# A change to a kernel

A Trainium2 kernel in raw Bass. Each change is traced through the code before it is run; then its result is given, and at the end why.

## The inputs

From the reference program:

~~~python
D_MODEL = 1024
BATCH = 1
SEQ = 256
DEPTH = 2
GRID_W = 64
CTX_LEN = 256
Q_BLOCK = 128
ROPE_BASE = 10000.0
EPS = 1e-6
MLA_HEADS = 8
MLA_NOPE = 64
MLA_ROPE = 32
MLA_QK = MLA_NOPE + MLA_ROPE
MLA_V = 64
MLA_Q_RANK = 384
MLA_KV_RANK = 256
GQA_HEADS = 8
GQA_KV_HEADS = 2
GQA_GROUP = GQA_HEADS // GQA_KV_HEADS
GQA_DIM = 64
FOUR_GROUPS = 4
FOUR_GROUP_DIM = 128
FOUR_WIDTH = FOUR_GROUPS * FOUR_GROUP_DIM
D_FF = 2816
CONV_W = 3
N_BRANCH = 3
KV_COLS = MLA_KV_RANK + MLA_ROPE + 2 * GQA_KV_HEADS * GQA_DIM
Q_COLS = MLA_Q_RANK + GQA_HEADS * GQA_DIM
FOUR_START = KV_COLS + Q_COLS
GATE_START = FOUR_START + FOUR_WIDTH
IN_COLS = GATE_START + N_BRANCH * D_MODEL
N_MIXERS = 3
D_HEAD = 64
ROT_DIM = D_HEAD // 4
ROPE_THETA = 500000.0
PLE_DIM = 256
RMS_EPS = 1e-6
NEG_INF = -1e30
N_NORMS = 8
A_PAIRS = ((128, 1), (512, 4), (2048, 16))
A_HEADS = 8
A_BLOCK = 64
B_HEADS = 16
B_KV_HEADS = 4
B_RADIUS = 128
B_BLOCK = 128
C_HEADS = 16
NA_ROWS = 8
NA_COLS = 16
NA_QC = 16
def setup_inputs(seed=0):
    out = dict(first_inputs(seed))
    for name, value in second_inputs(seed + 1).items():
        if name != "x":
            out[name + "_2"] = value
    return out
def setup_inputs(seed=0):
    import zlib
    import numpy as np
    out = dict(_drawn_inputs(seed))
    spreads = {}
    factors = {'g_norm1': 8.0,
     'g_norm2': 5.304,
     'g_cq': 8.0,
     'g_ckv': 8.0,
     'g_qn_mla': 8.0,
     'g_kn_mla': 8.0,
     'g_qn_gqa': 8.0,
     'g_kn_gqa': 8.0,
     'conv_b': 6.952,
     'b_sink_2': 8.0,
     'norm_g_2': 8.0}
    for name, (base, spread) in spreads.items():
        noise = np.random.default_rng([zlib.crc32(name.encode()), seed]).standard_normal(out[name].shape)
        drawn = base * np.exp(spread * noise) if base else spread * noise
        out[name] = __import__('jax').numpy.asarray(drawn.astype(out[name].dtype))
    for name, factor in factors.items():
        out[name] = (out[name] * factor).astype(out[name].dtype)
    return out
~~~

## The kernel

This version passes the check below. Parts that the changes do not touch are left out, as marked.

~~~python
from contextlib import ExitStack
import numpy as np
import concourse.bass as bass
from concourse import mybir
F32 = mybir.dt.float32
F32R = mybir.dt.float32r
ALU = mybir.AluOpType
ACT = mybir.ActivationFunctionType
AX_X = mybir.AxisListType.X
P = 128
T = 256
NT = T // P
# ... lines 13 to 17 left out
T_COS = T // 2 + 1
MLA_H, NOPE, ROPE, MLA_V = 8, 64, 32, 64
QK = NOPE + ROPE
Q_RANK, KV_RANK = 384, 256
GQA_H, GQA_KV, DH = 8, 2, 64
# ... lines 23 to 27 left out
C_VG = C_KG + GQA_KV * DH
C_CQ = C_VG + GQA_KV * DH
C_QG = C_CQ + Q_RANK
C_F = C_QG + GQA_H * DH
# ... lines 32 to 35 left out
A_G, A_H = 3, 8
A_PAIRS = ((128, 1), (512, 4), (2048, 16))
B_H, B_KV = 16, 4
B_RADIUS = 128
ROT = DH // 4
NEG = -1e30
# ... lines 42 to 47 stand in the diff
CTX, LAT = 0, 1
def offsets(parts):
    out, at = {}, 0
    for name, n in parts:
# ... lines 52 to 60 left out
ROW_PARTS = [("sink", B_H)]
for _l in range(DEPTH):
    ROW_PARTS += [(f"kn{_l}", QK), (f"qn{_l}", QK), (f"kg{_l}", DH), (f"qg{_l}", DH)]
ROWS, N_ROWS = offsets(ROW_PARTS)
CONSTS, N_CONSTS = offsets([("ident", P), ("cs", NT * T), ("cd", FD), ("sd", FD),
                            ("cm", NT * ROPE // 2), ("sm", NT * ROPE // 2), ("cg", NT * DH // 2), ("sg", NT * DH // 2),
# ... lines 67 to 69 left out
A_KEYS = T + (A_G - 1) * P
# ... lines 71 to 76 left out
COUNTS = ("n", "u", "x", "tk", "rq", "rr", "a", "v", "pn", "sa", "sd", "sq", "nt", "ng")
class Stage:
    def __init__(self, kind, counts, before, l=None, s=None, which=None, splits=None, full=None, kc=None, units=None,
                 w=None, conv=None, name=None, heads=None, chunks=None, part=None, j=None, half=None, dup=None, wide=None, blocks=None, pad=None, mod=None):
        self.kind, self.counts = kind, counts
        self.l, self.s, self.which, self.splits, self.full, self.kc, self.units = l, s, which, splits, full, kc, units
        self.w, self.conv, self.name, self.heads, self.chunks, self.part = w, conv, name, heads, chunks, part
        self.j, self.half, self.dup, self.wide, self.blocks, self.pad, self.mod = j, half, dup, wide, blocks, pad, mod
        (self.n, self.u, self.x, self.tk, self.rq, self.rr, self.a, self.v, self.pn, self.sa, self.sd,
         self.sq, self.nt, self.ng) = (before[k] for k in COUNTS)
def plan():
    out = []
    def add(kind, n=0, u=0, x=0, tk=0, rq=0, rr=0, a=0, v=0, pn=0, sa=0, sd=0, sq=0, nt=0, ng=0, **args):
        out.append((kind, dict(n=n, u=u, x=x, tk=tk, rq=rq, rr=rr, a=a, v=v, pn=pn, sa=sa, sd=sd, sq=sq, nt=nt, ng=ng), args))
    def gemm(kind, units, kc, **args):
        add(kind, n=units * len(slot_shapes(kc)), u=units, kc=kc, units=units, **args)
    def attend(name, heads, blocks, s, mod=None):
        used = sum(c["u"] for _, c, _ in out) + 1
        pad = (1 - used) % PAIRS
        add("attn", u=1 + pad, a=heads, tk=heads * blocks * 2 * P // SN, sa=heads // 2, name=name, s=s,
            heads=heads, blocks=blocks, pad=pad, mod=mod)
    add("mod", u=1, mod=(0, 0, 4, ()))
    for l in range(DEPTH):
        for s in (CTX, LAT):
# ... lines 101 to 132 left out
            if full:
# ... lines 134 to 137 left out
                out[-1][1]["rr"] = out[-1][1]["sa"] = 4
# ... lines 139 to 148 left out
    def gained(l, j, half):
        add("post", rq=2, rr=2 * NT, l=l, j=j, half=half)
# ... lines 151 to 157 left out
    out[-1][1]["rr"] = 2 * NT
    for l in range(DEPTH):
        ffn(l, 0)
        normed(l, 2)
        if l == 0:
            gemm("qkv", 3 * A_G * A_H * DH // SN, KD, w=("a_wqkv_2", 0))
            add("rope2", rr=2, heads=2 * A_G * A_H, dup=0)
            add("qkt", tk=A_G * A_H // 2, dup=0)
            attend("a", A_H, A_KEYS // P, LAT)
            gemm("wo2", 2, 4, w=("a_wo_2", 0), l=l, j=3, half=1.0)
        else:
            gemm("qkv", (B_H + 2 * B_KV) * DH // SN, KD, w=("b_wqkv_2", 0))
            add("rope2", rr=4, heads=B_H + B_KV, dup=1)
            add("qkt", tk=B_H // 4 + B_KV // 2, dup=1)
            attend("b", B_H, NT, LAT)
# ... lines 173 to 182 left out
    stages, before = [], dict.fromkeys(COUNTS, 0)
    for kind, counts, args in out:
        stages.append(Stage(kind, counts, before, **args))
        before = {k: before[k] + counts[k] for k in COUNTS}
    return stages, before
def head_pairs(st):
    if st.name == "own":
        return [("mla", c, c) for c in range(MLA_H // 2)] + [("gqa", c, MLA_H // 2 + c) for c in range(GQA_H // 2)]
    return [(st.name, c, c) for c in range(st.heads // 2)]
# ... lines 192 to 197 stand in the diff
    return 2 * c if c < 4 else c + 4 if c < 8 else 2 * (c - 8) + 1
def slot_shapes(kc):
    shapes = [min(SK, kc - k) for k in range(0, kc, SK)]
# ... lines 201 to 205 left out
    if st.kind not in ("gates", "up") or st.units < 2 * PAIRS:
# ... lines 207 to 212 left out
def rounds(st, j, i, h, ring, lead=0):
    per = len(slot_shapes(st.kc))
    return i * (PAIRS * per // ring) + ((st.n + lead + j * per + h) // ring + 1)
def over_units(eng, st, body, chain=None, steps=0):
# ... lines 217 to 234 left out
def at(x, n=1):
    return slice(x, x + n) if isinstance(x, int) else bass.ds(x, n)
# ... lines 237 to 242 left out
def wait_transposed(eng, tr_free, q):
    for b in range(2):
        wait_count(eng, tr_free[b], (q + 1 - b) // 2)
# ... lines 246 to 253 left out
STAGES, TOTAL = plan()
def build(nc, dram, out):
    with ExitStack() as ctx:
        def sem(name):
            return ctx.enter_context(nc.semaphore(name))
        def sb(name, shape):
            return ctx.enter_context(nc.sbuf_tensor(name, shape, F32))
        raw = sb("raw", [P, RAW, SK, SN])
        resid = [sb("resid_ctx", [P, NT, D]), sb("resid_lat", [P, NT, D])]
        consts = sb("consts", [P, N_CONSTS])
        cols = sb("cols", [P, N_COLS])
        rows = sb("rows", [P, N_ROWS])
        ones = sb("ones", [P, P])
# ... lines 267 to 273 stand in the diff
        mhalf = sb("mhalf", [P, 16])
        nmx = sb("nmx", [P, 8])
        den = sb("den", [P, 16])
        rden = sb("rden", [P, 16])
        cbuf = sb("cbuf", [P, 2, 2, T])
        sil = sb("sil", [P, 2, T])
        fprod = sb("fprod", [P, 2, T])
        spectra = sb("spectra", [P, 2, T])
        def region(size, tensors):
            made = []
            for name, offset, shape, dt in tensors:
                with ExitStack() as lay:
                    if offset:
                        lay.enter_context(nc.sbuf_tensor(f"before_{name}", [P, offset], F32))
                    made.append(lay.enter_context(nc.sbuf_tensor(name, shape, dt)))
            sb(f"region_{tensors[0][0]}", [P, size])
# ... lines 290 to 303 left out
        pp = sb("pp", [P, 3072])
# ... lines 305 to 307 left out
        sizes = [("qkv", NT * C_GATE), ("qT", MLA_H * T), ("qgT", GQA_H // 2 * T), ("gT", 24 * T), ("kT", MLA_H * 2 * T),
                 ("kgT", GQA_KV * 2 * T), ("v", 2 * NT * MLA_H * MLA_V), ("vg", 2 * NT * GQA_KV * DH)]
        o1, n1 = offsets(sizes)
        W_A, W_B = 3 * A_G * A_H * DH, (B_H + 2 * B_KV) * DH
        sizes = [("qkv", NT * W_A), ("qT", 12 * T), ("kT", 12 * T), ("sm", 4 * 513), ("mask", N_MASK + N_ORDER), ("pT", DEPTH * 2 * T)]
        o2, n2 = offsets(sizes)
        (qkv1, qT1, qgT, gT, kT1, kgT, v1, vg, oThi1, oTlo1, fThi1, fTlo1,
         qkvA, qkvB, kdupB, sgate, sgained, qT2, kT2, sm, mask, order, pT, phi, plo, oThi2, oTlo2, fThi2, fTlo2) = region(max(n1, n2), [
# ... lines 316 to 322 left out
             ("b1_vg", o1["vg"], [P, 2 * NT, GQA_KV, DH], F32),
# ... lines 324 to 329 left out
             ("b2_kdup", 8192, [P, NT, B_KV, 2, DH], F32),
# ... lines 331 to 338 left out
             ("b2_phi", 2048, [P, 2, T], F32R),
             ("b2_plo", 2048 + 2 * T, [P, 2, T], F32R),
             ("b2_ohi", 0, [P, KD, T], F32R),
# ... lines 342 to 347 stand in the diff
        diag = {2: pp[:, 2 * KD * P:3 * KD * P], 5: xn[:, 0, :]}
        kdup1 = sil.reshape([P, 2 * T])[:, :].rearrange("p (t k e d) -> p t k e d", t=NT, e=2, d=DH)
        scratch = cbuf.reshape([P, 4 * T])
# ... lines 351 to 355 left out
        ident = const("ident", P)
# ... lines 357 to 365 left out
        S = ctx.enter_context(nc.psum_tensor("S", [P, 4 * SN], F32))
# ... lines 367 to 377 left out
        tr_free = [sem("tr0_free"), sem("tr1_free")]
# ... lines 379 to 396 left out
        rows_ready = sem("rows_ready")
# ... lines 398 to 506 left out
        def split_weights(st, j, i, k, on_slot, which=None):
            per = len(slot_shapes(st.kc))
            for h in which or range(per):
                n0 = st.n + LEAD + j * per + h
# ... lines 511 to 515 left out
        def over_chunks(eng, st, split, before, between, after, chain=None, steps=0):
# ... lines 517 to 530 left out
        def loaded(n):
            if not isinstance(n, int):
                return slice(0, SK), slice(0, SN)
            st = [z for z in STAGES if z.counts["n"] and z.n <= n][-1]
# ... lines 535 to 541 left out
            return slice(0, shapes[h]), slice(0, width)
        def hi_part(act, n0, n, raw_round, split_round):
            z, w = loaded(n)
            act.wait_ge(slot_full[n0 % RAW], raw_round * 32)
            wait_count(act, bank_done[1], n + (1 - SPLIT))
            act.copy(whi[:, n0 % SPLIT, z, w], raw[:, n0 % RAW, z, w]).then_inc(hi_done, 1)
        def lo_part(eng, n0, n, raw_round, split_round):
            eng.wait_ge(hi_done, n + 1)
            z, w = loaded(n)
            eng.tensor_tensor(wlo[:, n0 % SPLIT, z, w], raw[:, n0 % RAW, z, w], whi[:, n0 % SPLIT, z, w].bitcast(F32), ALU.subtract)\
               .then_inc(lo_done[n0 % SPLIT], 1)
# ... lines 553 to 556 left out
        def operand(st):
# ... lines 558 to 561 left out
            if st.kind == "four2" or st.kind == "attn" and st.name == "own":
# ... lines 563 to 568 left out
        def pick(q, outs):
            srcs = [TB[q % 2][0:dst.shape[0], n * T:(n + 1) * T] for n, (dst, _, _) in enumerate(outs)]
            return [(src, dst, sc, bi) for src, (dst, sc, bi) in zip(srcs, outs)]
        def turned(st):
            outs = []
            if st.kind == "ctrans":
                outs = [(unsplit[:, c, :], col(f"gc{st.l}", c), None) for c in range(5 if st.full else 2)]
            elif st.kind == "gqat":
                keys = slice(st.s * T, (st.s + 1) * T)
                outs = [(kgT[:, g, keys], None, None) for g in range(GQA_KV)]
                if st.full:
                    outs += [(qgT[:, c, :], None, None) for c in range(GQA_H // 2)]
            elif st.kind == "mlat":
                keys = slice(st.s * T, (st.s + 1) * T)
                outs = [(kT1[:, h, keys], None, None) for h in range(MLA_H)]
# ... lines 584 to 594 stand in the diff
            nb, t = st.blocks, s % 2
            per = SN // P
            return [(q, [(TB[q % 2][:, :].rearrange("p (c n) -> p c n", c=per),
                          to[:, n * per:(n + 1) * per, t * P:(t + 1) * P], None, None)])
                    for n, q in enumerate(turn_banks(st, s))]
        def before(st, kind):
            return [z for z in STAGES[:STAGES.index(st)] if z.kind == kind][-1]
        def parts_of(st):
            if st.kind != "ctrans":
                return {}
            return {q: (2 * n, 2 * n + len(parts)) for n, (q, parts) in enumerate(turned(st))}
        def split_kv(copy, st, k, b):
            src = acc(st, k, b).rearrange("p (h d) -> p h d", h=4)
            keys = kcat[:, b, k * 4 * QK:(k + 1) * 4 * QK].rearrange("p (h d) -> p h d", h=4)
            copy(keys[:, :, 0:NOPE], src[:, :, 0:NOPE])
            return copy(v1[:, st.s * NT + b, 4 * k:4 * k + 4, :], src[:, :, NOPE:NOPE + MLA_V])
        block = ctx.enter_context(nc.Block())
        @block.sync
        def _(sp):
# ... lines 614 to 638 left out
            def load_mod(st, i):
                g = mod_base[st] + i
                wait_count(sp, mod_used, g - 1)
                src = mod_source(st, i)
                for z in range(MOD_SLOTS):
                    for c in range(SK):
                        sp.dma_start(modw[:, g % 2 * MOD_SLOTS + z, c, :], src[:, z * SK + c, :]).then_inc(mod_full[g % 2], 16)
# ... lines 646 to 652 left out
            def load_unit(st, k, j, i):
                per = len(slot_shapes(st.kc))
                for h in range(per):
                    n0 = st.n + j * per + h
                    r = n0 % RAW
                    wait_count(sp, lo_done[(n0 - RAW) % SPLIT], rounds(st, j, i, h, SPLIT, -RAW))
                    src, kc, n = source(st, k, h)
# ... lines 660 to 669 left out
            for st in STAGES:
                def load_gain():
                    if st is gains[0]:
                        sp.wait_ge(gtb_free, 1)
                    else:
                        before = gains[gains.index(st) - 1]
                        wait_units(sp, bank_free, before.u + before.units)
# ... lines 677 to 703 left out
        def _(pe):
# ... lines 705 to 713 left out
            def mod_fold(st):
                pe.wait_ge(mod_copied, mods.index(st) + 1)
# ... lines 716 to 731 left out
            def turn_sum(st):
                wait_count(pe, rows_ready, st.rr - 2 * NT)
# ... lines 734 to 738 left out
                for t in range(NT):
                    pe.wait_ge(factor_diag, NT * seams.index(st) + t + 1)
# ... lines 741 to 745 left out
            def turn_half(st, hf):
# ... lines 747 to 749 left out
                for t in range(NT):
                    pe.wait_ge(rows_ready, st.rr - 2 * NT + hf * NT + t + 1 - (hf and st in seams))
# ... lines 752 to 766 left out
            def product(st, hi, lo, fm, inner_unit=None):
# ... lines 768 to 776 left out
                def passes(b, j, r, kc, c0, n, first, last, fresh, pieces):
# ... lines 778 to 791 left out
                    for m in range(2):
                        w0 = m * (SN // 2) + b * P if st.kind == "up" else (2 * b + m) * P
                        for c in range(kc):
# ... lines 795 to 799 left out
                            for z, (w, x) in enumerate(terms):
# ... lines 801 to 805 left out
                                if (m * kc + c) * 3 + z in pieces:
                                    for cols_ in (slice(0, PIECE), slice(PIECE, T)):
# ... lines 808 to 852 left out
            def wait_operand(st):
                pe.wait_ge(opnd_lo, st.sa + st.counts["sa"])
                wait_count(pe, opnd_dve, st.sd + st.counts["sd"])
            def transposes(q, blocks, parts=P):
                b = q % 2
                if q >= 2:
                    pe.wait_ge(tr_free[b], q // 2)
# ... lines 860 to 868 stand in the diff
                    parts = []
                    for j in range(2):
                        lo = slice(j * DH, (j + 1) * DH)
                        if name == "mla":
                            h = 2 * c + j
                            parts.append([(qT1[0:QK, h, rows_q], kT1[0:QK, h, 0:nb * P])])
                        elif name == "gqa":
                            parts.append([(qgT[lo, c, rows_q], kgT[lo, 2 * c // (GQA_H // GQA_KV), 0:nb * P])])
                        elif name == "b":
                            parts.append([(qT2[lo, c, rows_q], kT2[lo, 2 * c // (B_H // B_KV), :])])
                        else:
                            parts.append([(qT2[lo, g * A_H // 2 + c, rows_q],
                                           kT2[lo, g * A_H // 2 + c, rows_q if g else slice(0, T)]) for g in range(A_G)])
# ... lines 882 to 884 left out
                    for both in zip(*parts):
# ... lines 886 to 896 left out
                def values(s):
# ... lines 898 to 900 left out
                    for q in (turn_banks(st, s - 1) + turn_banks(st, s))[-2:]:
                        pe.wait_ge(tr_free[q % 2], q // 2 + 1)
                    pe.wait_ge(rden_ready, st.a + s + 1)
                    wait_count(pe, pair_free, st.a // 2 + p - (0 if st.mod else 1))
                    for t in range(2):
                        m = (st.a + s - 1 + t) % 8 * 2
                        for j in range(2):
                            pe.matmul(G[j * DH:(j + 1) * DH, T + t * P:T + (t + 1) * P],
                                      rden[:, m + j:m + j + 1].to_broadcast([P, DH]), ident, start=True, stop=True, skip_group_check=True)
                    for z in range(nb):
                        for j in range(2):
                            h = 2 * c + j
                            tiles = [slice(0, T)]
# ... lines 914 to 917 left out
                            elif name == "b":
                                v0 = (B_H + B_KV + h // (B_H // B_KV)) * DH
                                v = qkvB[:, z, v0:v0 + DH]
                            else:
                                v0 = (2 * A_G * A_H + max(0, z - 1) * A_H + h) * DH
                                if z >= NT:
                                    tiles = [slice(t * P, (t + 1) * P) for t in range(2)]
                            for t, rows_q in enumerate(tiles):
                                if name == "a":
                                    v = qkvA[:, z if z < NT else t, v0:v0 + DH]
                                mm = pe.matmul(G[j * DH:(j + 1) * DH, rows_q], v, turned_[:, j * nb + z, rows_q],
                                               start=z == 0, stop=z == nb - 1, skip_group_check=True)
                    mm.then_inc(pair_done, 1)
# ... lines 931 to 938 stand in the diff
                        mod_unit(st, st.mod[3].index(s))
                    if st.mod and s == first_branch(st, n):
                        product(branches, oThi1, oTlo1, True, 0)
# ... lines 942 to 946 left out
            for st in STAGES:
# ... lines 948 to 970 left out
                elif st.kind == "ctrans":
                    pe.wait_ge(rows_ready, st.rr)
                    base = rows_base(st)
                    srcs = [base, base + P] + ([C_CQ + c * P for c in range(Q_RANK // P)] if st.full else [])
                    for n in range(st.counts["tk"]):
                        transposes(st.tk + n, [qkv1[:, t, c0:c0 + P] for c0 in srcs[2 * n:2 * n + 2] for t in range(NT)])
# ... lines 977 to 980 left out
                elif st.kind == "gqat":
                    transposes(st.tk, [kdup1[:, t, g].rearrange("p e d -> p (e d)") for g in range(GQA_KV) for t in range(NT)])
                    for n in range(1, st.counts["tk"]):
                        c0 = C_QG + (n - 1) * 2 * P
                        transposes(st.tk + n, [qkv1[:, t, c:c + P] for c in (c0, c0 + P) for t in range(NT)])
                    wait_operand(before(st, "ctrans"))
# ... lines 987 to 1001 left out
                elif st.kind == "mlat":
                    pe.wait_ge(rows_ready, st.rr)
                    for n in range(st.counts["tk"]):
                        src = kcat if n < 4 else qcat
                        h0 = 2 * (n % 4)
                        transposes(st.tk + n, [src[:, t, h * QK:(h + 1) * QK] for h in (h0, h0 + 1) for t in range(NT)], QK)
# ... lines 1008 to 1025 stand in the diff
                    if st.part == 0 and first_branch(before(st, "attn"), MLA_H + GQA_H) is not None:
                        product(st, oThi1, oTlo1, True, 1)
                    else:
                        product(st, oThi1, oTlo1, True)
                elif st.kind == "gate_rows":
                    pe.wait_ge(gate_diag, gates.index(st) + 1)
# ... lines 1032 to 1045 left out
        def _(act):
# ... lines 1047 to 1049 left out
            def units(st, evacuate=None):
                def hi(n0, n, *slot):
                    if not in_seam(n, seam_starts):
                        hi_part(act, n0, n, *slot)
# ... lines 1054 to 1078 left out
            def evac(q, parts):
                act.wait_ge(tr_done[0], q // 2 + 1)
                for src, dst, scale, bias in parts:
                    if scale is None:
                        ins = act.copy(dst, src)
                    elif bias is None:
                        ins = act.activation(dst, src, ACT.Copy, scale=scale)
                    else:
                        ins = act.activation(dst, src, ACT.Identity, scale=scale, bias=bias)
                ins.then_inc(tr_free[0], 1)
# ... lines 1089 to 1105 left out
            for n in range(LEAD - 1):
                hi_part(act, n, n, n // RAW + 1, n // SPLIT + 1)
            for st in STAGES:
# ... lines 1109 to 1117 stand in the diff
                if st.kind == "norm" and not inside(st):
                    if st.which == "1" and st is not norms[0] and not early(STAGES[STAGES.index(st) - 1]):
                        for t in range(NT):
# ... lines 1121 to 1125 left out
                if st.kind == "norm2":
                    for c in range(KD):
                        if c == KD // 2:
                            n = STAGES[STAGES.index(st) + 1].n + LEAD
# ... lines 1130 to 1134 left out
                        src, dst = half_turned(st, c), by_rows(st)[0][:, c, :]
                        if by_residue(st):
                            src, dst = by_token(src), by_class(dst)
                        act.activation(dst, src, ACT.Copy, scale=col(f"n{st.l}{st.j}", c)).then_inc(hhi_done, 1)
                    act.wait_ge(rows_ready, st.rr)
# ... lines 1140 to 1155 left out
                elif st.kind == "gates":
                    prep = before(st, "prep")
                    if prep in shared and st.part == 0:
                        for t in range(NT):
                            for z, (c0, n) in enumerate(((0, KV_RANK), (C_CQ, Q_RANK))):
                                if t or z:
                                    act.wait_ge(rows_squared, 4 * shared.index(prep) + 2 * t + z)
                                act.activation(squared[:, 0:n], qkv1[:, t, c0:c0 + n], ACT.Square, scale=n ** -0.5,
                                               accum_out=ms[:, t, z:z + 1]).then_inc(rows_squared, 1)
                    def scaled_rows(prep):
                        for t in range(NT):
                            act.wait_ge(rs_ready, prep.rq + t + 1)
                            act.copy(vg[:, prep.s * NT + t], qkv1[:, t, C_VG:C_CQ].rearrange("p (k d) -> p k d", d=DH))
                            for z, (c0, n) in enumerate(((0, KV_RANK), (C_CQ, Q_RANK))):
                                c = slice(c0, c0 + n)
# ... lines 1171 to 1193 left out
                elif st.kind == "four2":
                    for g in range(FG):
                        act.wait_ge(extra_done[g % 2], st.x + g // 2 + 1)
                        act.copy(fourAB[:, g, T:], acc(st, g // 2, g % 2)[:, 0:T]).then_inc(bank_free[g % 2], 1)
                    for g in range(FG):
# ... lines 1199 to 1208 stand in the diff
                        act.wait_ge(pair_done, pair0 + p + 1)
                        act.copy(osum[:, 2 + p % 2, :], value_bank(st, p)[:, T:2 * T]).then_inc(rden_spread, 1)
                    def sums_hi(p):
                        act.wait_ge(pair_free, pair0 + p + 1)
                        act.copy(hi[:, pairs_[p][2], :], osum[:, p % 2, :]).then_inc(opnd_hi, 1)
                    for s in range(n + VALUE_LAG + 4):
# ... lines 1215 to 1220 stand in the diff
                                for q in turn_banks(st, s - 3):
                                    act.wait_ge(tr_done[q % 2], q // 2 + 1)
                            for j in range(2):
                                if st.name == "own":
                                    s0 = (2 * (s % 2) + j) * SN
                                    src, dst = S[:, s0:s0 + width], prob[:, s % 3, j, 0:width]
                                else:
                                    w = width + (st.name == "b")
                                    src, dst = sm[:, s % 2, j, 0:w], prob[:, s % 3, j, 0:w]
                                act.activation(dst, src, ACT.Exp, scale=scale, bias=nmx[:, g % 4 * 2 + j:g % 4 * 2 + j + 1],
                                               accum_out=den[:, g % 8 * 2 + j:g % 8 * 2 + j + 1]).then_inc(exp_done, 1)
                        if TURN_LAG <= s < n + TURN_LAG:
                            for q, parts in prob_banks(st, s - TURN_LAG):
                                if q % 2 == 0:
                                    p = (s - TURN_LAG) // 2
                                    if p >= 2:
                                        act.wait_ge(pair_done, pair0 + p - 1)
                                    evac(q, parts)
# ... lines 1239 to 1275 left out
                elif st.kind == "up":
                    def chunk2(k, j, i):
                        if isinstance(k, int) and k == 0:
                            act.wait_ge(rsum_done, wides.index(st) + 1)
# ... lines 1280 to 1287 left out
                elif st.kind == "qkv":
                    rows_out = qkvA if st.w[0] == "a_wqkv_2" else qkvB
# ... lines 1290 to 1325 left out
                elif st.kind == "wo1":
                    def half_squares(k, b):
                        act.wait_ge(half_ready, 4 * wo1s.index(st) + 2 * k + b + 1)
# ... lines 1329 to 1342 left out
                elif st.counts["n"]:
                    units(st)
                    if st.kind == "br" and st.part:
                        for z in range(4):
                            act.wait_ge(rows_ready, st.rr + z + 1)
                            hi_operand(st, 2 * z, 2 * z + 2)
        @block.vector
        def _(dve):
# ... lines 1351 to 1372 left out
            def evac(q, parts):
                dve.wait_ge(tr_done[1], q // 2 + 1)
                for src, dst, scale, bias in parts:
                    if scale is None:
                        ins = dve.tensor_copy(dst, src)
                    elif bias is None:
                        ins = dve.tensor_scalar(dst, src, scale, None, ALU.mult)
                    else:
                        ins = dve.tensor_scalar(dst, src, scale, bias, ALU.mult, ALU.add)
                ins.then_inc(tr_free[1], 1)
# ... lines 1383 to 1414 left out
            def prep_rows(st):
# ... lines 1416 to 1418 left out
                for t in range(NT):
# ... lines 1420 to 1435 left out
                    if st in shared:
                        first = 0
                        dve.wait_ge(rows_squared, 4 * shared.index(st) + 2 * t + 2)
# ... lines 1439 to 1441 left out
                for t in range(NT):
# ... lines 1443 to 1464 left out
                    if st in shared:
                        dve.wait_ge(rows_scaled, NT * shared.index(st) + t + 1)
                    dve.tensor_copy(kdup1[:, t, :, 1], k3).then_inc(rows_ready, 1)
                    yield
            def rope_rows(st):
# ... lines 1470 to 1477 left out
                if not st.dup:
                    for t in range(NT):
# ... lines 1480 to 1483 left out
                        dve.tensor_copy(ssq[:, 0, 3:4], mhalf[:, 0:1]).then_inc(rows_ready, 1)
# ... lines 1485 to 1491 left out
                for part in range(2):
                    for t in range(NT):
                        evacuated(t, part + 2)
                        heads(t, part * B_H // 2, B_H // 2)
                        dve.tensor_copy(ssq[:, 0, 3:4], mhalf[:, 0:1]).then_inc(rows_ready, 1)
                        yield
            def head_rows(st):
# ... lines 1499 to 1508 left out
                for t in range(NT):
# ... lines 1510 to 1519 left out
                    dve.tensor_copy(ssq[:, 0, 3:4], mhalf[:, 0:1]).then_inc(rows_ready, 1)
# ... lines 1521 to 1523 left out
            def gated(st, k, b):
# ... lines 1525 to 1532 left out
                elif st is last1:
                    add.then_inc(rows_ready, 1)
                    dve.wait_ge(rows_ready, st.rr + 2 * k + b + 1)
                else:
                    link(add)
            def half_row(post, t, hf):
# ... lines 1539 to 1542 left out
                dve.scalar_tensor_tensor(x, y[:, t, c], rs[:, t, 0:1], x, ALU.mult, ALU.add).then_inc(rows_ready, 1)
            def factor(post, t):
                dve.wait_ge(rs_ready, post.rq + t + 1)
                dve.tensor_scalar(diag2[:, t, :], ident, rs[:, t, 0:1], None, ALU.mult).then_inc(factor_diag, 1)
# ... lines 1547 to 1554 left out
            def row_diag(st, t):
                dve.wait_ge(rs_ready, st.rq + t + 1)
                dve.tensor_scalar(diag2[:, t, :], ident, rs[:, t, 0:1], None, ALU.mult).then_inc(diag_done, 1)
            def split_chunks(st, n):
                for c in (2 * n, 2 * n + 1):
                    dve.wait_ge(chunk_done, norms.index(st) * KD + c + 1)
# ... lines 1561 to 1570 left out
            sinks = rows[:, ROWS["sink"]:ROWS["sink"] + B_H]
            link(dve.tensor_scalar(sinks, sinks, float(DH) ** 0.5, None, ALU.mult))
            for l in range(DEPTH):
                for name, d in (("qn", QK), ("qg", DH)):
# ... lines 1575 to 1577 left out
            link(dve.tensor_reduce(fold, ident.rearrange("p (z c) -> p c z", c=MOD_W)[:, MOD_W // 2:, :], AX_X, ALU.add))
# ... lines 1579 to 1583 left out
            def mod_columns(st, free):
                l, first, count, _ = st.mod
                per = SN // P
                dve.wait_ge(mod_folded, mods.index(st) + 1)
# ... lines 1588 to 1597 left out
            for st in STAGES:
                if st.counts["u"]:
                    wait_units(dve, bank_free, st.u)
                if st.kind == "norm" and not inside(st):
# ... lines 1602 to 1606 left out
                    elif st is not norms[0]:
                        if not early(STAGES[STAGES.index(st) - 1]):
# ... lines 1609 to 1612 left out
                    for n in range(KD // 2):
                        if st.which == "2" and n == 2:
                            slot = STAGES[STAGES.index(st) + 1].n + LEAD - 1
                            lo_part(dve, slot, slot, None, None)
                        split_chunks(st, n)
# ... lines 1618 to 1624 stand in the diff
                            dve.wait_ge(tr_free[1], q // 2 + 1)
                            split_operand(st, *split[q])
                if st.kind == "norm2":
                    for c in range(KD):
                        if st in seams:
                            post = STAGES[STAGES.index(st) - 1]
                            if c == 0:
                                dve.wait_ge(turned_done, st.nt + KD // 2)
                                dve.wait_ge(rows_ready, st.rr - 3)
                            elif c == 2:
                                half_row(post, 0, 1)
                                half_row(post, 1, 1)
                                dve.wait_ge(rows_ready, st.rr - 2)
                            elif c == 4:
                                half_row(post, 1, 0)
                                dve.wait_ge(rows_ready, st.rr)
# ... lines 1641 to 1643 left out
                        if c == KD // 2:
                            n = STAGES[STAGES.index(st) + 1].n + LEAD - 1
                            lo_part(dve, n, n, None, None)
                        dve.wait_ge(hhi_done, st.nt + c + 1)
                        src, dst, hi = half_turned(st, c), by_rows(st)[1][:, c, :], by_rows(st)[0][:, c, :].bitcast(F32)
                        if by_residue(st):
                            src, dst, hi = by_token(src), by_class(dst), by_class(hi)
                        dve.scalar_tensor_tensor(dst, src, col(f"n{st.l}{st.j}", c), hi, ALU.mult, ALU.subtract)\
# ... lines 1652 to 1655 left out
                    if st.wide:
                        for t in range(NT):
                            dve.wait_ge(rs_ready, st.rq + t + 1)
                            dve.tensor_scalar(diag2[:, t, :], ident, rs[:, t, 1:2], None, ALU.mult).then_inc(diag_done, 1)
# ... lines 1660 to 1668 left out
                elif st.kind == "in":
# ... lines 1670 to 1677 left out
                    if st.part in (0, 2):
                        work = prep_rows(before(st, "prep")) if st.part == 0 else head_rows(before(st, "heads"))
                        def lo_and_rows(n0, *slot):
                            lo_part(dve, n0, *slot)
# ... lines 1682 to 1700 left out
                elif st.kind == "gates":
                    rows_work = head_rows(before(st, "heads")) if st.part else prep_rows(before(st, "prep"))
                    def lo_and_rows(n0, *slot):
                        lo_part(dve, n0, *slot)
# ... lines 1705 to 1711 left out
                elif st.kind == "four2":
# ... lines 1713 to 1718 left out
                    for g in range(FG):
                        dve.wait_ge(four_hi, FG * fours.index(st) + g + 1)
                        dve.tensor_tensor(oTlo1[:, lo_at(8 + g), :], spectrum[g], oThi1[:, 8 + g, :].bitcast(F32),
                                          ALU.subtract).then_inc(opnd_dve, 1)
                elif st.kind == "attn":
# ... lines 1724 to 1729 stand in the diff
                    def weighted(p):
                        out_, o, r = osum[:, p % 2, :], value_bank(st, p)[:, 0:T], osum[:, 2 + p % 2, :]
# ... lines 1732 to 1737 left out
                    for s in range(n + VALUE_LAG + 2):
                        if st.mod and s >= VALUE_LAG + 2 and s % 2 == 0:
                            weighted((s - VALUE_LAG - 2) // 2)
                        if s < n:
# ... lines 1742 to 1744 left out
                            if st.name == "own":
                                dve.tensor_reduce(nmx[:, m:m + 2], banks_[:, 2 * (s % 2):2 * (s % 2) + 2, 0:width], AX_X, ALU.max,
                                                  negate=True).then_inc(max_done, 1)
                            else:
# ... lines 1749 to 1753 left out
                                for j in range(2):
                                    first = -3e38 if st.name == "a" else sinks[:, 2 * c + j:2 * c + j + 1]
                                    step(dve.tensor_tensor_reduce(sm[:, s % 2, j, 0:width], banks_[:, 2 * (s % 2) + j, 0:width],
                                                                  mask[:, s % 2, m0:m0 + width], 1.0, first,
# ... lines 1758 to 1763 stand in the diff
                            dve.wait_ge(exp_done, 2 * g + 2)
                            dve.reciprocal(rden[:, m], den[:, m]).then_inc(rden_ready, 1)
                        if TURN_LAG <= s < n + TURN_LAG:
                            for q, parts in prob_banks(st, s - TURN_LAG):
                                if q % 2 == 1:
# ... lines 1769 to 1771 left out
                                    evac(q, parts)
# ... lines 1773 to 1779 left out
                    if st.mod:
                        mod_columns(st, 1 + st.pad)
                        dve.wait_ge(mod_done, mods.index(st) + 1)
# ... lines 1783 to 1786 left out
                elif st.kind == "br":
                    if st.part:
                        gate_matrix(gates[[z.u > st.u for z in gates].index(True)])
                    def merge(n, j, i):
                        k = n + 2 * st.part
                        for b in range(2):
                            bank(st, b, n)
                            m = (k % 2) * 4 + 2 * b
                            src = acc(st, j, b).rearrange("p (m t) -> p m t", m=2)
                            g = gT[:, (k // 2) * KD + m:(k // 2) * KD + m + 2, :]
                            y = yT[:, m:m + 2, :]
                            if k < 2:
                                dve.tensor_tensor(y, src, g, ALU.mult).then_inc(bank_free[b], 1)
                                continue
                            tmp = scratch[:, b * SN:(b + 1) * SN].rearrange("p (m t) -> p m t", m=2)
                            dve.tensor_tensor(tmp, src, g, ALU.mult).then_inc(bank_free[b], 1)
# ... lines 1803 to 1807 left out
                            else:
                                add.then_inc(rows_ready, 1)
                    units(st, merge)
                    if st.part:
                        dve.wait_ge(rows_ready, st.rr + 4)
# ... lines 1813 to 1863 left out
                elif st.kind == "up":
                    def times(k, j, i):
                        if isinstance(k, int) and k == 0:
                            dve.wait_ge(rsb_ready, wides.index(st) + 1)
# ... lines 1868 to 1877 left out
                elif st.kind == "qkv":
                    rows_out = qkvA if st.w[0] == "a_wqkv_2" else qkvB
# ... lines 1880 to 1886 left out
                    rope2 = STAGES[STAGES.index(st) + 1]
                    work = rope_rows(rope2)
                    def lo_and_rope(k, j, i):
                        left = 2 * (k > 0) if rope2.dup else 4 * (k >= 2 * A_G)
                        def lo(n0, n, *slot):
                            nonlocal left
                            if not lo_by_pool(st, n0) and not in_seam(n, seam_ends | seam_starts):
                                lo_part(dve, n0, n, *slot)
                            if left:
                                left -= 1
                                next(work, None)
                        split_weights(st, j, i, k, lo)
# ... lines 1899 to 1904 stand in the diff
                    post = STAGES[STAGES.index(st) + 1]
                    per = len(slot_shapes(st.kc))
                    late = st.kind == "down"
# ... lines 1908 to 1922 left out
                elif st.kind == "pgate":
                    def gate_gain(k, j, i):
                        if k == 0:
                            dve.wait_ge(gain_loaded, 16 * (st.pn + 1))
                        for b in range(2):
                            c = slice(k * SN, (k + 1) * SN)
# ... lines 1929 to 1931 left out
                elif st.kind == "pproj":
                    def embed(k, j, i):
                        for b in range(2):
                            bank(st, b, k)
                            c = slice(k * SN, (k + 1) * SN)
                            dve.tensor_tensor(ybuf[:, b, c], acc(st, j, b), sgate[:, b, c], ALU.mult).then_inc(embedded, 1)
                        for b in range(2):
                            c = slice(k * SN, (k + 1) * SN)
# ... lines 1940 to 1942 left out
                elif st.counts["n"]:
                    units(st)
                elif st.kind == "post":
# ... lines 1946 to 1949 left out
                    if st is not STAGES[-1]:
# ... lines 1951 to 1953 left out
                        dve.wait_ge(old_turned, seams.index(STAGES[STAGES.index(st) + 1]) + 1)
# ... lines 1955 to 1962 left out
        def _(pool):
# ... lines 1964 to 1968 left out
            for st in STAGES:
# ... lines 1970 to 2013 left out
                if st.kind == "attn":
                    for p, (_, _, c) in enumerate(head_pairs(st)):
                        hi, lo_ = operand(st)
                        pool.wait_ge(opnd_hi, st.sa + p + 1)
                        minus(lo_[:, lo_at(c) if st.name == "own" else c, :], osum[:, p % 2, :], hi[:, c, :]).then_inc(opnd_lo, 1)
# ... lines 2019 to 2032 left out
def tables():
# ... lines 2034 to 2052 left out
    parts = [np.eye(P), tiles(np.concatenate([ct[:, :T_COS], s_t[:, 1:T_COS - 1]], 1)), cd, sd, tiles(cm), tiles(sm_), tiles(cg), tiles(sg),
# ... lines 2054 to 2058 left out
    own = [np.concatenate([v[t * P:(t + 1) * P, t * P:(t + 1) * P] for t in range(NT)]) for v in spread]
# ... lines 2060 to 2095 left out
~~~

## The check

Each version is built for the chip and then run in the instruction-level simulator with its race detector on. The run must end, and the outputs must be finite and agree with the reference within bounds. A version can fail by a data race, a semaphore race, a deadlock, NaN or inf, wrong values, a read of memory that it has not written, or a refusal by the build. The simulator fills memory that was never written with NaN and refuses most reads of bytes that still belong to an earlier tile. The race detector takes semaphore waits and drains, with what follows from them, as order. Queue order serves between TensorE's matmuls and transposes, except in the row-tile case below; on another engine it does not order a compute instruction's write after an earlier compute instruction's read, whatever the distance. It also counts as data races, when nothing orders them, two engines on one PSUM bank and 32-partition quadrant, reads included; two matmuls from different row tiles of one tiling mode into one bank and quadrant; and two Pool instructions in which different Q7 cores both read or both write the same 16 partitions, the cores being counted from each operand's start partition. A wait on an engine's compute instruction covers its earlier compute instructions. Most reads of SBUF or PSUM bytes last written under another tensor's name are refused, padding included.

## Change 1, to the kernel above

~~~diff
--- before.py
+++ after.py
@@ -42,6 +42,7 @@
 RAW, SPLIT = 4, 4
 SK, SN = 2, 512
 TURN_LAG, VALUE_LAG = 3, 4
+TURNED = (3, 5, 7, 9, 12), (2, 3, 4, 5, 6)
 LEAD = 3
 LINES, SHIFT = 64, 16
 PAIRS = 3
@@ -192,6 +193,10 @@
 def turn_banks(st, s):
     per = st.blocks * 2 * P // SN
     return [st.tk + per * s + j for j in range(per)]
+def turn_order(dup):
+    if dup:
+        return [(0, 0), (0, 1), (1, 0), (1, 1), (1, 2), (1, 3), (0, 2), (0, 3)] + [(1, c) for c in range(4, B_H // 2)]
+    return [(q, g * A_H // 2 + c) for c in range(A_H // 2) for q in (1, 0) for g in range(A_G)]
 def column_unit(st, k):
     return (k + 2) % 3 if st.kind == "qkv" and st.units == 3 else k
 def lo_at(c):
@@ -267,7 +272,6 @@
         modT = sb("modT", [P, DEPTH, 6 * KD, 2])
         amul = sb("amul", [P, DEPTH, 2, KD, 2])
         silz = sb("silz", [P, KD, MOD_W])
-        warm = sb("warm", [P, 1])
         ms = sb("ms", [P, 2, 16])
         ssq = sb("ssq", [P, 2, 4])
         rs = sb("rs", [P, 2, 16])
@@ -342,6 +346,7 @@
              ("b2_olo", KD * T, [P, KD, T], F32R),
              ("b2_fhi", 0, [P, NF, T], F32R),
              ("b2_flo", NF * T, [P, NF, T], F32R)])
+        warm = sb("warm", [P, 1])
         fourAB = xn.reshape([P, NT * D])[:, :].rearrange("p (g n) -> p g n", g=FG)
         spectrum = [spectra[:, g, :] if g < 2 else fourAB[:, g, 0:T] for g in range(FG)]
         yT = kT1[:, :, T:2 * T]
@@ -584,11 +589,7 @@
                 if st.full:
                     outs += [(qT1[:, h, :], None, None) for h in range(MLA_H)]
             elif st.kind == "qkt":
-                nq = B_H // 2 if st.dup else A_G * A_H // 2
-                nk = B_KV if st.dup else nq
-                outs = [(qT2[:, c, :], None, None) for c in range(nq)]
-                keys = [(kT2[:, c, :], None, None) for c in range(nk)]
-                outs = keys + outs if st.dup else outs + keys
+                outs = [((qT2 if q else kT2)[:, c, :], None, None) for q, c in turn_order(st.dup)]
             return [(st.tk + n // 2, pick(st.tk + n // 2, outs[n:n + 2])) for n in range(0, len(outs), 2)]
         def prob_banks(st, s):
             to = probT[s // 2 % 2]
@@ -860,9 +861,23 @@
                 for n, blk in enumerate(blocks):
                     tr = pe.transpose(TB[b][0:parts, n * P:(n + 1) * P], blk, ident)
                 tr.then_inc(tr_done[b], 1)
+            def turn_heads(st, n0, n1):
+                src, w = (qkvB, 0) if st.dup else (qkvA, A_G * A_H * DH)
+                for n in range(n0, n1):
+                    blks = []
+                    for q, c in turn_order(st.dup)[2 * n:2 * n + 2]:
+                        for t in range(NT):
+                            if not q and st.dup:
+                                blks.append(kdupB[:, t, c].rearrange("p e d -> p (e d)"))
+                            else:
+                                blks.append(src[:, t, (0 if q else w) + c * P:(0 if q else w) + (c + 1) * P])
+                    if st.dup and n == st.counts["tk"] - 2:
+                        pe.wait_ge(rows_ready, st.rr)
+                    transposes(st.tk + n, blks)
             def attention(st):
                 pairs_ = head_pairs(st)
                 nb, n = st.blocks, 2 * len(pairs_)
+                heads2 = before(st, "qkt") if st.name != "own" else None
                 def scores(s):
                     name, c, _ = pairs_[s // 2]
                     rows_q = slice(s % 2 * P, (s % 2 + 1) * P)
@@ -931,8 +946,13 @@
                 branches = STAGES[STAGES.index(st) + 1]
                 wait_units(pe, bank_free, st.u)
                 for s in range(n + VALUE_LAG):
+                    if heads2 and s in (2, 4):
+                        ready = heads2.counts["tk"] if s == 4 else 2 if heads2.dup else 2 * A_G
+                        wait_transposed(pe, tr_free, heads2.tk + ready)
                     if s < n:
                         scores(s)
+                    if heads2 and s < 4:
+                        turn_heads(heads2, *TURNED[heads2.dup][s:s + 2])
                     if TURN_LAG <= s < n + TURN_LAG:
                         turn(s - TURN_LAG)
                     if st.mod and s in st.mod[3]:
@@ -1008,18 +1028,8 @@
                     wait_transposed(pe, tr_free, st.tk + st.counts["tk"])
                 elif st.kind == "qkt":
                     pe.wait_ge(rows_ready, st.rr - 2 if st.dup else st.rr)
-                    nq = (A_G * A_H if not st.dup else B_H) // 2
-                    src, w = (qkvB, B_H * DH) if st.dup else (qkvA, A_G * A_H * DH)
-                    blks = [src[:, t, c * P:(c + 1) * P] for c in range(nq) for t in range(NT)]
-                    if st.dup:
-                        blks = [kdupB[:, t, g].rearrange("p e d -> p (e d)") for g in range(B_KV) for t in range(NT)] + blks
-                    else:
-                        blks += [src[:, t, w + c * P:w + (c + 1) * P] for c in range(nq) for t in range(NT)]
-                    for n in range(st.counts["tk"]):
-                        if st.dup and n == st.counts["tk"] - 2:
-                            pe.wait_ge(rows_ready, st.rr)
-                        transposes(st.tk + n, blks[4 * n:4 * n + 4])
-                    wait_transposed(pe, tr_free, st.tk + st.counts["tk"])
+                    turn_heads(st, 0, TURNED[st.dup][0])
+                    wait_transposed(pe, tr_free, st.tk + TURNED[st.dup][0])
                 elif st.kind == "attn":
                     attention(st)
                 elif st.kind == "br":
@@ -1109,9 +1119,11 @@
                 if st.counts["u"]:
                     wait_units(act, bank_free, st.u)
                 split = parts_of(st)
-                for q, parts in turned(st):
+                for q, parts in turned(st)[:TURNED[st.dup][0] if st.kind == "qkt" else None]:
                     if q % 2 == 0:
                         evac(q, parts)
+                        if st.kind == "qkt" and q == st.tk:
+                            act.activation(warm[:, :], ident[:, 0:1], ACT.Exp)
                         if split:
                             act.wait_ge(tr_free[0], q // 2 + 1)
                             hi_operand(st, *split[q])
@@ -1199,10 +1211,12 @@
                         act.wait_ge(four_sums, 3 * (FG * fours.index(st) + g + 1))
                         act.copy(oThi1[:, 8 + g, :], spectrum[g]).then_inc(four_hi, 1)
                 elif st.kind == "attn":
-                    act.activation(warm[:, :], ident[:, 0:1], ACT.Exp)
+                    if st.name == "own":
+                        act.activation(warm[:, :], ident[:, 0:1], ACT.Exp)
                     pairs_ = head_pairs(st)
                     width, n = st.blocks * P, 2 * len(pairs_)
                     scale = 1.0 if st.name == "own" else DH ** -0.5
+                    heads2 = before(st, "qkt") if st.name != "own" else None
                     hi = operand(st)[0]
                     pair0 = st.a // 2
                     def spread(p):
@@ -1215,6 +1229,10 @@
                         g = st.a + s
                         if st.mod and s >= VALUE_LAG + 2 and s % 2 == 0 and s < n + VALUE_LAG + 2:
                             spread((s - VALUE_LAG - 2) // 2)
+                        if heads2 and s < 4:
+                            for q, parts in turned(heads2)[slice(*TURNED[heads2.dup][s:s + 2])]:
+                                if q % 2 == 0:
+                                    evac(q, parts)
                         if s < n:
                             act.wait_ge(max_done, g + 1)
                             if s >= 3:
@@ -1618,7 +1636,7 @@
                         if st is norms[0] and n + 1 < LEAD:
                             lo_part(dve, n + 1, n + 1, None, None)
                 split = parts_of(st)
-                for q, parts in turned(st):
+                for q, parts in turned(st) if st.kind != "qkt" else turned(st)[1:TURNED[0][0] * (1 - st.dup)]:
                     if q % 2 == 1:
                         evac(q, parts)
                         if split:
@@ -1724,6 +1742,7 @@
                     pairs_ = head_pairs(st)
                     width, n = st.blocks * P, 2 * len(pairs_)
                     banks_ = S.reshape([P, 4, SN])
+                    heads2 = before(st, "qkt") if st.name != "own" else None
                     if st.name == "a":
                         dve.wait_ge(ld_mask, 48)
                     pair0 = st.a // 2
@@ -1758,6 +1777,10 @@
                                                                   ALU.add, ALU.max, nmx[:, m + j:m + j + 1]))
                                 step.settle()
                                 dve.tensor_scalar(nmx[:, m:m + 2], nmx[:, m:m + 2], -float(DH) ** -0.5, None, ALU.mult).then_inc(max_done, 1)
+                        if heads2 and s < 4:
+                            for q, parts in turned(heads2)[slice(*TURNED[heads2.dup][s:s + 2])]:
+                                if q % 2 == 1:
+                                    evac(q, parts)
                         if 2 <= s < n + 2:
                             g = st.a + s - 2
                             m = slice(g % 8 * 2, g % 8 * 2 + 2)
@@ -1899,6 +1922,8 @@
                         rows0(k, j, i)
                     dve.wait_ge(rs_ready, st.rq)
                     over_units(dve, st, lo_and_rope)
+                    if rope2.dup:
+                        evac(*turned(STAGES[STAGES.index(rope2) + 1])[1])
                     for _ in work:
                         pass
                 elif st.kind == "wo2" or st.kind == "down":
~~~

### Trace

1. Hunks in order.
   - `TURNED` holds transpose-bank cut points: (3,5,7,9,12) for "a" and (2,3,4,5,6) for "b".
   - `turn_order` gives one (q or k, chunk) order.
   - `warm` is allocated after the regions.
   - `turned` uses the new order for qkt.
   - PE gets `turn_heads`, calls it in qkt for the first banks and in attention at s = 0..3, and gains waits at s = 2 and 4.
   - ACT evacuates fewer banks in qkt, puts the Exp `warm` there, and evacuates the remaining even banks in attention.
   - DVE evacuates odd banks in qkt only for "a", has one early `evac` at the end of the "b" qkv stage, and takes the rest in attention.
   - Touched: TB[0], TB[1], `tr_done`, `tr_free`, qT2, kT2, qkvA, qkvB, kdupB.

2. Does `turn_order` cover each chunk once?
   - For dup 0, each c in 0..3 gives q chunks c, 4+c, 8+c and then the same k chunks. That is 24 entries, 12 banks, equal to `tk=A_G * A_H // 2`.
   - For dup 1 there are 12 entries: k0 k1, q0 q1, q2 q3, k2 k3, q4 q5, q6 q7. That is 6 banks, equal to 16//4 + 4//2.
   - PE sources agree with the destinations. "a" q starts at column c*128 and k at 1536 + c*128, while "b" k comes from `kdupB[:, t, c]` and q from qkvB c*128. PE and the evacuators read the same list, so sources and targets match.

3. Are the operands present before `scores(s)`?
   - "a": s = 0,1 uses c = 0, banks 0..2, covered by `wait_transposed(pe, tr_free, st.tk + TURNED[st.dup][0])` with tk+3. At s = 2, c = 1 needs banks 3..5. These are issued at s = 0 (3,4) and s = 1 (5,6), and the wait asks for tk+6. At s = 4 the wait asks for tk+12; s = 2 issued 7,8 and s = 3 issued 9,10,11.
   - "b": s = 0..3 uses q0, q1 and k0 (`2 * c // 4` is 0 for c = 0,1), all in banks 0,1. At s = 4 all six are waited for; banks 2..5 go out at s = 0..3. The last pair, c = 7, reads k3.
   - `(q + 1 - b) // 2` counts the even or odd banks below q, so each wait covers exactly the wanted evacuations.

4. Is the bank order on PE still increasing? Attention's own `turn(s - TURN_LAG)` starts at s = 3, after `turn_heads(heads2, 9, 12)` in the same trip. Its banks begin at the attention's tk, past those of qkt. `tr_free[b] >= q // 2` therefore still names the preceding use of that TB bank.

5. Who evacuates each bank?
   - The slices assume an even qkt tk, since DVE takes `[1:3]` for "a" and index 1 for "b". Printed counts are even: "own" attention adds heads*blocks/2 with 16 heads, "a" attention adds 8*4/2 = 16, a full ctrans, gqat and mlat give 3+3+8 and a short set 1+1+4. Other counts are left out.
   - With even tk, "a" gives ACT 0,2 and DVE 1 in qkt; attention gives DVE 3; 5; 7; 9,11 and ACT 4; 6; 8; 10. "b" gives ACT 0 in qkt, DVE 1 early, then ACT 2, DVE 3, ACT 4, DVE 5. Each bank is taken once, in rising order per semaphore.

6. Can the early DVE `evac` in qkv for "b" hang?
   - It waits for bank 1, and PE issues that after `rows_ready >= st.rr - 2`, so two of the four rope increments must precede it on DVE.
   - `left = 2*(k > 0)` over three units gives four `next(work)` calls, with four slots per unit leaving room for two each.
   - Lines 1485 to 1491 are left out, so the yields for the K rows are not seen. `column_unit` puts K and V in unit 0, so two steps during unit 1 fit the K rows of both t, and two during unit 2 fit part 0 of both t.
   - Four steps therefore end just after the second increment. Nothing in bank 0 or 1 needs part 1, since the `st.rr` wait sits at n = 4 (s = 2). The remaining `work` runs afterwards, so the printed lines form no cycle.

7. Does attention stall around s = 2..3 for "a"?
   - PE at s = 2 needs banks 3, 4 and 5. DVE evacuates 3 after max(0) and 5 after max(1), and ACT evacuates 4 before exp(0).
   - At s = 3 PE issues scores(3), then banks 9, 10, 11; bank 11 needs bank 9 freed. DVE reaches that after max(3), which needs scores(3), already issued, and sm[1] freed by exp(1).
   - ACT at s = 3 evacuates bank 10 and then waits on `tr_done` for `turn(0)`, which needs banks 10 and 11 freed and not exp(3). The chain ends.

8. Could a transpose source be overwritten now that transposes run inside attention?
   - oThi2 sits at offset 0 and oTlo2 at 2048, in the range the row buffers may use. Their writers, `sums_hi` and the Pool `minus`, follow `pair_free` for pair 0, which follows `pair_done` from matmuls issued after every `turn_heads`. The Trainium skill's TensorE page has matmuls start and complete in program order, and a transpose is a matmul, so that wait covers the reads.
   - For "b", rope part 1 writes columns 512..1023 while banks 1,2 read 0..511. Banks 4,5 wait for `st.rr`. No race opens.

9. Could the new writes hit live bytes?
   - The early write to qT2[:, 0:2] comes after `tr_done` from PE, which follows all of PE's reads for the preceding stages, flo in this region included. DVE's later evacuations target chunks other than those being scored, and q and k reads follow step 3's waits.
   - PSUM: in these transposes PE writes TB[b] only after `tr_free[b]`, and each TB bank is evacuated by one engine.

10. `warm` and legality.
   - The tensor is written by ACT only, and its source `ident` is long loaded. Region 1 totals 20800 words, and the aliased layouts seen stay inside, so `warm` after it overlaps nothing seen. The total size does not change.
   - The Exp call moves to the qkt evacuation; own attention keeps its call. PSUM to SBUF copies on ACT and DVE are legal.
   - Slices: `turned(st)[1:0]` is empty for "b", and `TURNED[st.dup]` is evaluated only for qkt.

11. Weighing. The riskiest new access is the early DVE evacuation of bank 1 for "b". It is closed by the wait on `st.rr - 2`, met by four `next(work)` calls, with the yield count resting on unseen lines. Operand use in the scores is closed by the waits at s = 2 and s = 4. No failure follows from the printed lines, so the forecast is that the version passes.

Verdict before the run: it passes the check (chance of passing: 86 in 100).

### Result

The version passed the check.

## Why change 1 passed

A near version read memory that it had not written, or went out of bounds:

~~~text
RuntimeError: Attempt to read data for sbuf tensor b2_kT (id: 90) accessed memory that's potentially conflicting with
  - b1_kT (line 291, 
~~~

From that version to this one (the hunks that bear on the fault; 5 others are left out):

~~~diff
--- before.py
+++ after.py
@@ -43,4 +43,5 @@
 SK, SN = 2, 512
 TURN_LAG, VALUE_LAG = 3, 4
+TURNED = (3, 5, 7, 9, 12), (2, 3, 4, 5, 6)
 LEAD = 3
 LINES, SHIFT = 64, 16
@@ -946,10 +947,11 @@
                 wait_units(pe, bank_free, st.u)
                 for s in range(n + VALUE_LAG):
+                    if heads2 and s in (2, 4):
+                        ready = heads2.counts["tk"] if s == 4 else 2 if heads2.dup else 2 * A_G
+                        wait_transposed(pe, tr_free, heads2.tk + ready)
                     if s < n:
                         scores(s)
-                    if heads2 and s < 2:
-                        turn_heads(heads2, 2 + 2 * s, 4 if s == 0 else heads2.counts["tk"])
-                        if s == 1:
-                            wait_transposed(pe, tr_free, heads2.tk + heads2.counts["tk"])
+                    if heads2 and s < 4:
+                        turn_heads(heads2, *TURNED[heads2.dup][s:s + 2])
                     if TURN_LAG <= s < n + TURN_LAG:
                         turn(s - TURN_LAG)
@@ -1027,6 +1029,6 @@
                 elif st.kind == "qkt":
                     pe.wait_ge(rows_ready, st.rr - 2 if st.dup else st.rr)
-                    turn_heads(st, 0, 2)
-                    wait_transposed(pe, tr_free, st.tk + 2)
+                    turn_heads(st, 0, TURNED[st.dup][0])
+                    wait_transposed(pe, tr_free, st.tk + TURNED[st.dup][0])
                 elif st.kind == "attn":
                     attention(st)
~~~

The easiest place to break is the first score of the "a" attention, which reads three groups at once: `kT2[lo, g * A_H // 2 + c, ...]` with c = 0 needs key chunks 0, 4 and 8. `turn_order(0)` begins q0, q4, q8, k0, k4, k8, so bank 1 carries k0 and bank 2 carries k4 and k8. Three banks must be turned and copied out before `scores(0)`.

The passing version sets `TURNED[0][0]` to 3, and qkt does `turn_heads(st, 0, TURNED[st.dup][0])` followed by a wait for `st.tk + 3`. The later cuts hold too: `2 * A_G` = 6 banks are awaited at s = 2 and all 12 at s = 4.

The near version ran `turn_heads(st, 0, 2)` and waited for `st.tk + 2`. Its next call, which turns banks 2 and 3, came after `scores(0)`, so k4 and k8 had not been written under b2_kT. The message says a read of b2_kT touched bytes conflicting with b1_kT, and the check's rule refuses a read of bytes last written under another tensor's name. The read is likely the g = 1 product of `scores(0)`, since g = 0 uses k0; the message names no instruction. The "b" order puts k0, k1 and q0, q1 in banks 0 and 1, so two banks suffice there.

The trace in hindsight. The forecast was right. Step 3 decided it: "s = 0,1 uses c = 0, banks 0..2" with the wait at tk+3 is exactly the count that the near version missed. No step of it fails. Step 11 credits the score operands only to the waits at s = 2 and s = 4; the first pair rests on the qkt wait that step 3 quotes. It also ranks the early "b" evacuation as the riskiest, while the near run broke at the first "a" scores. Steps 5 and 6 rested in part on left-out lines (the remaining bank counts, the yields for the K rows); the pass shows that no hang or race arose there in the simulator. A chip run is not run.

To carry over. When transposes are deferred past the first scores, list for each score step every chunk it reads, map each to its bank in the new order, and check that the wait before that step covers the highest one, separately for each attention kind.
